# Mixed-weight hand-off between VectorE, ScalarE and TensorE: rounding, remainder and readiness counts per mixed pair

A Trainium2 kernel in raw Bass, reviewed for correctness before it was run.

## The reference

~~~python
import math
import jax
import jax.numpy as jnp
from jax import lax
import numpy as np
D_MODEL = 2048
BATCH = 1
SEQ = 256
DEPTH = 2
N_MIXERS = 2
N_ATTN_LAYERS = (DEPTH + 1) // 2
N_CONV_LAYERS = DEPTH // 2
HEAD_DIM = 128
N_HEADS = D_MODEL // HEAD_DIM
N_KV_HEADS = 4
N_REP = N_HEADS // N_KV_HEADS
IDX_HEADS = 16
IDX_DIM = 64
TOPK_MAX = 256
Q_BLOCK = 128
CONV_WIDTH = 3
FFN_HIDDEN = int(math.ceil(8 * D_MODEL / 3 / 256) * 256)
ROPE_THETA = 10000.0
RMS_EPS = 1e-6
Q_COLS = N_HEADS * HEAD_DIM
KV_COLS = N_KV_HEADS * HEAD_DIM
QI_COLS = IDX_HEADS * IDX_DIM
ATTN_IN_COLS = Q_COLS + 2 * KV_COLS + QI_COLS + IDX_DIM + IDX_HEADS
ATTN_SPLITS = (Q_COLS, Q_COLS + KV_COLS, Q_COLS + 2 * KV_COLS,
               Q_COLS + 2 * KV_COLS + QI_COLS, Q_COLS + 2 * KV_COLS + QI_COLS + IDX_DIM)
kernel_name = "hybrid_dsa_shortconv_swiglu"
def _rmsnorm(x, g):
    xf = x.astype(jnp.float32)
    y = xf * lax.rsqrt(jnp.mean(xf * xf, axis=-1, keepdims=True) + RMS_EPS)
    return (y * g.astype(jnp.float32)).astype(x.dtype)
def _rope_tables(seq_len, dim):
    inv_freq = 1.0 / (ROPE_THETA ** (jnp.arange(0, dim, 2, dtype=jnp.float32) / dim))
    ang = jnp.arange(seq_len, dtype=jnp.float32)[:, None] * inv_freq[None, :]
    return jnp.cos(ang)[None, :, None, :], jnp.sin(ang)[None, :, None, :]
def _rope(x, cos, sin):
    xf = x.astype(jnp.float32)
    x1, x2 = jnp.split(xf, 2, axis=-1)
    out = jnp.concatenate([x1 * cos - x2 * sin, x2 * cos + x1 * sin], axis=-1)
    return out.astype(x.dtype)
def _dsa_mixer(h, w_in, q_norm, k_norm, w_out):
    B, S, _ = h.shape
    proj = h @ w_in
    q, k, v, qi, ki, wi = jnp.split(proj, ATTN_SPLITS, axis=-1)
    q = q.reshape(B, S, N_HEADS, HEAD_DIM)
    k = k.reshape(B, S, N_KV_HEADS, HEAD_DIM)
    v = v.reshape(B, S, N_KV_HEADS, HEAD_DIM)
    qi = qi.reshape(B, S, IDX_HEADS, IDX_DIM)
    ki = ki.reshape(B, S, 1, IDX_DIM)
    cos_h, sin_h = _rope_tables(S, HEAD_DIM)
    cos_i, sin_i = _rope_tables(S, IDX_DIM)
    q = _rope(_rmsnorm(q, q_norm), cos_h, sin_h)
    k = _rope(_rmsnorm(k, k_norm), cos_h, sin_h)
    qi = _rope(qi, cos_i, sin_i)
    ki = _rope(ki, cos_i, sin_i)[:, :, 0, :]
    wi = wi * (IDX_HEADS ** -0.5 * IDX_DIM ** -0.5)
    topk = min(TOPK_MAX, S // 4)
    key_pos = jnp.arange(S)
    batch_idx = jnp.arange(B)[:, None, None]
    scale = HEAD_DIM ** -0.5
    def block(qb):
        start = qb * Q_BLOCK
        tq = start + jnp.arange(Q_BLOCK)
        qi_b = lax.dynamic_slice_in_dim(qi, start, Q_BLOCK, axis=1)
        wi_b = lax.dynamic_slice_in_dim(wi, start, Q_BLOCK, axis=1)
        q_b = lax.dynamic_slice_in_dim(q, start, Q_BLOCK, axis=1)
        rel = jax.nn.relu(jnp.einsum('bqhd,bsd->bqhs', qi_b, ki).astype(jnp.float32))
        idx_score = jnp.einsum('bqhs,bqh->bqs', rel, wi_b.astype(jnp.float32))
        causal = key_pos[None, None, :] <= tq[None, :, None]
        idx_score = jnp.where(causal, idx_score, -jnp.inf)
        _, sel = lax.top_k(idx_score, topk)
        k_sel = k[batch_idx, sel]
        v_sel = v[batch_idx, sel]
        q_g = q_b.reshape(B, Q_BLOCK, N_KV_HEADS, N_REP, HEAD_DIM)
        logits = jnp.einsum('bqgrd,bqkgd->bqgrk', q_g, k_sel).astype(jnp.float32) * scale
        valid = (sel <= tq[None, :, None])[:, :, None, None, :]
        p = jax.nn.softmax(jnp.where(valid, logits, -jnp.inf), axis=-1).astype(v.dtype)
        o = jnp.einsum('bqgrk,bqkgd->bqgrd', p, v_sel)
        return o.reshape(B, Q_BLOCK, N_HEADS * HEAD_DIM)
    o = lax.map(block, jnp.arange(S // Q_BLOCK))
    o = jnp.transpose(o, (1, 0, 2, 3)).reshape(B, S, N_HEADS * HEAD_DIM)
    return o @ w_out
def _shortconv_mixer(h, w_in, conv_w, w_out):
    proj = h @ w_in
    b_gate, c_gate, u = jnp.split(proj, 3, axis=-1)
    z = c_gate * u
    zp = jnp.pad(z, ((0, 0), (CONV_WIDTH - 1, 0), (0, 0)))
    y = conv_w[0] * zp[:, :-2] + conv_w[1] * zp[:, 1:-1] + conv_w[2] * zp[:, 2:]
    return (b_gate * y) @ w_out
def _swiglu(h, w_gate, w_up, w_down):
    return (jax.nn.silu(h @ w_gate) * (h @ w_up)) @ w_down
def setup_inputs(seed: int = 0) -> dict:
    key = jax.random.key(seed)
    ks = jax.random.split(key, 16)
    f32 = jnp.float32
    def w(k, shape, fan_in):
        return jax.random.normal(k, shape, f32) * (fan_in ** -0.5)
    def gain(k, shape):
        return 1.0 + 0.02 * jax.random.normal(k, shape, f32)
    na, nc = N_ATTN_LAYERS, N_CONV_LAYERS
    return {
        "x": jax.random.normal(ks[0], (BATCH, SEQ, D_MODEL), f32),
        "attn_norm": gain(ks[1], (na, D_MODEL)),
        "attn_w_in": w(ks[2], (na, D_MODEL, ATTN_IN_COLS), D_MODEL),
        "attn_q_norm": gain(ks[3], (na, HEAD_DIM)),
        "attn_k_norm": gain(ks[4], (na, HEAD_DIM)),
        "attn_w_out": w(ks[5], (na, N_HEADS * HEAD_DIM, D_MODEL), N_HEADS * HEAD_DIM),
        "conv_norm": gain(ks[6], (nc, D_MODEL)),
        "conv_w_in": w(ks[7], (nc, D_MODEL, 3 * D_MODEL), D_MODEL),
        "conv_w": w(ks[8], (nc, CONV_WIDTH, D_MODEL), CONV_WIDTH),
        "conv_w_out": w(ks[9], (nc, D_MODEL, D_MODEL), D_MODEL),
        "ffn_norm": gain(ks[10], (DEPTH, D_MODEL)),
        "ffn_w_gate": w(ks[11], (DEPTH, D_MODEL, FFN_HIDDEN), D_MODEL),
        "ffn_w_up": w(ks[12], (DEPTH, D_MODEL, FFN_HIDDEN), D_MODEL),
        "ffn_w_down": w(ks[13], (DEPTH, FFN_HIDDEN, D_MODEL), FFN_HIDDEN),
    }
def reference(x, attn_norm, attn_w_in, attn_q_norm, attn_k_norm, attn_w_out,
              conv_norm, conv_w_in, conv_w, conv_w_out,
              ffn_norm, ffn_w_gate, ffn_w_up, ffn_w_down):
    for i in range(DEPTH):
        j = i // N_MIXERS
        if i % N_MIXERS == 0:
            x = x + _dsa_mixer(_rmsnorm(x, attn_norm[j]), attn_w_in[j], attn_q_norm[j],
                               attn_k_norm[j], attn_w_out[j])
        else:
            x = x + _shortconv_mixer(_rmsnorm(x, conv_norm[j]), conv_w_in[j], conv_w[j], conv_w_out[j])
        x = x + _swiglu(_rmsnorm(x, ffn_norm[i]), ffn_w_gate[i], ffn_w_up[i], ffn_w_down[i])
    return x
_drawn_inputs = setup_inputs
def setup_inputs(seed=0):
    import zlib
    import numpy as np
    out = dict(_drawn_inputs(seed))
    spreads = {}
    factors = {'attn_q_norm': 8.0, 'attn_k_norm': 8.0, 'conv_norm': 2.828, 'ffn_norm': 3.277}
    for name, (base, spread) in spreads.items():
        noise = np.random.default_rng([zlib.crc32(name.encode()), seed]).standard_normal(out[name].shape)
        drawn = base * np.exp(spread * noise) if base else spread * noise
        out[name] = jnp.asarray(drawn.astype(out[name].dtype))
    for name, factor in factors.items():
        out[name] = (out[name] * factor).astype(out[name].dtype)
    return out
~~~

## The kernel before

This version passed the check below.

Parts that the change does not touch are left out, as marked.

~~~python
from contextlib import ExitStack
import numpy as np
import concourse.bass as bass
from concourse import mybir
from concourse.alu_op_type import AluOpType as ALU
ACT = mybir.ActivationFunctionType
F32 = mybir.dt.float32
F32R = mybir.dt.float32r
AX_X = mybir.AxisListType.X
P = 128
TOK = 256
D = 2048
KT = D // P
HEADS, KV, REP, HD = 16, 4, 4, 128
IH, ID = 16, 64
F = 5632
FT = F // P
TOPK = 64
EPS = 1e-6
RING = 4
DEEP = 8
SLOT = 1024
WIDE, NARROW = 512, 256
COLS = ((0, 128), (128, 384))
FILL = -3.0e38
TAKEN = -3.3e38
DROP = -1.0e30
S_KI = 0
S_QI = S_KI + 4
S_QKV = S_QI + 4 * 4
S_AO = S_QKV + KV * 12
S_GU0 = S_AO + 4 * 8
S_DN0 = S_GU0 + (FT // 4) * 16
S_CV = S_DN0 + 4 * 22
S_CO = S_CV + 4 * 24
S_GU1 = S_CO + 4 * 8
S_DN1 = S_GU1 + (FT // 4) * 16
S_END = S_DN1 + 4 * 22
BLOCKS = FT // 4
# ... lines 40 to 46 left out
def trunk(nc, x, attn_w_in, attn_w_out, conv_w_in, conv_w_out, w_gate, w_up, w_down,
          gains, head_gains, conv_taps, tables, mats, bounds, out):
    with ExitStack() as ctx:
        def sb(name, shape, dt=F32, stack=ctx):
            return stack.enter_context(nc.sbuf_tensor(name, shape, dt))
        def sem(name):
            return ctx.enter_context(nc.semaphore(name))
# ... lines 54 to 146 left out
        ps = ctx.enter_context(nc.psum_tensor("ps", [P, 8, 512], F32))
        COS_H, SIN_H, COS_I, SIN_I = (tab[:, i, :] for i in range(4))
        ps_heads = ps[:, 4:7, :].rearrange("p b c -> p (b c)")
        IDENT = mat[:, 0, :]
        MEAN_D, MEAN_H, ROT_H, ROT_I, DUP, DUP_ROT = (mat_a[:, i, :] for i in range(6))
# ... lines 152 to 283 left out
        X_BANKS = (2, 6)
        STREAM_BANKS = ((0, 2), (2, 4), (0, 2))
        QI_BANKS = ((0, 2), (2, 4))
        START_WIDTHS = (4 * (ID + IH), SLOT)
        ROW_BANKS = ((2, 3), (0, 1))
        P1, P2, P3, P4, P5, P6, P7, P8 = 0, 2, 4, 3, 1, 6, 7, 5
        MIXED_PAIRS = (2, 3, 5, 6)
        LAST_MIXED = (2, 5, 6)
        MOVED = 6
        FORM_PLACE = {3: 0, 6: 1, 2: 2, 5: 3}
        CONV_PLACE = {4: 0, 2: 1, 6: 2}
        MIXED_BY_CHUNK = tuple(tuple(kp for kp in MIXED_PAIRS if kp // 2 == j) for j in range(4))
        EVICTS = 6
        EVICT_NO = {P6: 1, P7: 2, P5: 4, P2: 5, P4: 5, P3: 6, P8: 6}
        DN_PAIRS = (6, 9, 12, 15, 18)
        TAIL_PAIRS = 3
        DOWN_SLOTS = (*((j // 2, j % 2) for j in range(FT - 2 * TAIL_PAIRS)),
                      *((kp, side) for side in range(2) for kp in range(FT // 2 - TAIL_PAIRS, FT // 2)))
        DOWN_EVICTS = 4
        CONV_FORMS = (4, 6, 2)
        FORM_SLOTS = (7, 13, 19, 25, 31)
        TAKE_SLOT = 41
        CONV_UNITS = 4
        LAYER_EVICTS = EVICTS * (BLOCKS + CONV_UNITS) + 2 * DOWN_EVICTS
        LAYER_UNITS = BLOCKS + 2 + CONV_UNITS
        CONV_PAIRS = ((4, 6), *((2, 4, 6),) * (CONV_UNITS - 1))
        CONV_MIXED = sum(map(len, CONV_PAIRS))
        FFN_MIXED, DN_MIXED = len(MIXED_PAIRS), len(DN_PAIRS)
        ALL_FFN_MIXED = (BLOCKS - 1) * FFN_MIXED + len(LAST_MIXED)
        LAYER_MIXED = ALL_FFN_MIXED + 2 * DN_MIXED + CONV_MIXED
        def mixed_of(i):
            return LAST_MIXED if isinstance(i, int) and i == BLOCKS - 1 else MIXED_PAIRS
        TURN_BANK, B_BANK, FFN_TURN = 0, 6, 6
        INDEX_SLOTS = 16
# ... lines 318 to 410 left out
        def _(pe):
# ... lines 412 to 651 left out
            def plain_slot(n, j, kp, side, pairs, operand, bank_free, p3_done=None):
                ends = kp == pairs - 1
                pe.wait_ge(lo_done, n + j + 1)
                for a, bank in enumerate(((P2, P4), (P3, P8))[side]):
                    if kp == 0:
                        bank_free(bank)
                    for kk in range(2):
                        mm = product(bank, half(operand, 2 * kp + kk, a), *half_slot(j % RING, kk),
                                     kp == 0 and kk == 0, ends and kk == 1)
                    if bank == P3 and p3_done is not None:
                        mm.then_inc(p3_done, 1)
                mm.then_inc(slot_used, 1)
            def mixed_pair(n, kp, mixed_pairs, count, operand, mixed_operand, bank_free):
                s = mixed_pairs.index(kp)
                first, last = s == 0, s == len(mixed_pairs) - 1
                k1, k2 = 2 * kp, 2 * kp + 1
                g, u = 2 * kp % RING, (2 * kp + 1) % RING
                if first:
                    for bank in (P1, P5):
                        bank_free(bank)
                pe.wait_ge(lo_done, n + 2 * kp + 1)
                product(P1, half(operand, k1, 0), *half_slot(g, 0), first, last)
                product(P2, half(operand, k2, 0), *half_slot(g, 1), False, False).then_inc(slot_used, 1)
                pe.wait_ge(lo_done, n + 2 * kp + 2)
                product(P3, mixed_operand(kp, s, 2), *half_slot(u, 1), False, False)
                product(P5, mixed_operand(kp, s, 0), *half_slot(u, 0), first, last).then_inc(slot_used, 1)
                if first:
                    bank_free(P6)
                    bank_free(P7)
                pe.wait_ge(t_ready, 2 * (count + s) + 1)
                product(P6, mixed_operand(kp, s, 1), t_hi[:, 2, :], t_lo[:, 2, :], first, last).then_inc(t_used, 1)
                pe.wait_ge(t_ready, 2 * (count + s) + 2)
                product(P4, half(operand, k2, 1), t_hi[:, 1, :], t_lo[:, 1, :], False, False)
                product(P7, mixed_operand(kp, s, 3), t_hi[:, 0, :], t_lo[:, 0, :], first, last).then_inc(t_used, 1)
            def evicted_of_ffn(layer, i, bank):
                if bank == P1:
                    pe.wait_ge(p1_taken, LAYER_UNITS * layer + i + 1)
                else:
                    pe.wait_ge(evicted, ffn_evicts(layer, i) + EVICT_NO[bank])
            def evicted_of_down(layer, u, bank):
                if bank == P1:
                    pe.wait_ge(p1_taken, LAYER_UNITS * layer + BLOCKS + u + 1)
                elif bank in (P5, P6, P7):
                    pe.wait_ge(evicted, down_evicts(layer, u) + EVICT_NO[bank])
                else:
                    columns_added = 2 * u + (1 if bank in (P2, P4) else 2)
                    if layer:
                        pe.wait_ge(out_ready, columns_added)
                    else:
                        pe.wait_ge(res_added, 4 + columns_added)
            def ffn(layer, first, q):
                def free_at_first(bank):
                    if bank in (P2, P4):
                        pe.wait_ge(res_added, 4 * q - 1)
                    elif bank in (P1, P5):
                        pe.wait_ge(res_added, 4 * q)
                    elif bank in (P6, P7):
                        pe.wait_ge(x_scaled, 16 * layer + 16)
                def body(i, first_time):
# ... lines 711 to 716 left out
                    for kp in range(KT // 2):
                        if first_time and kp % 2 == 0:
                            pe.wait_ge(xs_ready, 4 * q + kp // 2 + 1)
                        if kp in mixed_of(i):
                            last = isinstance(i, int) and i == BLOCKS - 1
                            if last and kp == MOVED:
                                pe.wait_ge(forms_moved, layer + 1)
                            mixed_pair(n, kp, mixed_of(i), LAYER_MIXED * layer + FFN_MIXED * i, xs,
                                       x_mixed_last if last else x_mixed, bank_free)
                        else:
# ... lines 727 to 736 left out
            def down(layer, first):
                blocks = BLOCKS * (layer + 1)
                for u in range(2):
# ... lines 740 to 752 left out
                    for j, (kp, side) in enumerate(DOWN_SLOTS):
                        if kp not in DN_PAIRS:
                            plain_slot(n, j, kp, side, FT // 2, hs, bank_free,
                                       half_made if u and layer and j == FT - 1 else None)
                        elif side == 0:
                            if u == 0:
                                pe.wait_ge(mixed_hidden_ready, DN_MIXED * layer + DN_PAIRS.index(kp) + 1)
                            mixed_pair(n, kp, DN_PAIRS, LAYER_MIXED * layer + ALL_FFN_MIXED + DN_MIXED * u, hs,
                                       hidden_mixed, bank_free)
                        if u == 0 and j == 2:
# ... lines 763 to 820 left out
        def _(act):
            def split(first, slots, per_loop=0, i=0, at=0, after_first=None):
                for j in range(at, at + slots):
# ... lines 824 to 828 left out
                    if first + j >= RING:
                        act.wait_ge(slot_used, n - (RING - 1))
                    nc.scalar.activation(w_hi[:, j % RING, :], stage[:, at, :], ACT.Copy).then_inc(hi_done, 1)
            def take_cross(banks, dst, n_done, sem_out, count=P):
                act.wait_ge(slot_used, n_done)
                b0, b1 = banks
                nc.scalar.activation(dst, ps[0:count, b0:b1, TOK:], ACT.Copy).then_inc(sem_out, 1)
            def stat(no):
                act.wait_ge(stat_made, no + 1)
# ... lines 838 to 845 left out
            def res_high(q, j, bank=TURN_BANK):
                act.wait_ge(res_turned, 4 * q + j + 1)
                for m in range(4):
                    k = 4 * j + m
                    nc.scalar.activation(xs[:, k, 0:TOK], ps[:, bank + m // 2, TOK * (m % 2):TOK * (m % 2 + 1)],
                                         ACT.Copy, scale=gain[:, q, k:k + 1]).then_inc(res_hi, 1)
            def forms_high(q, j):
                done = 4 * (q // 2) + j
                act.wait_ge(res_turned, 4 * q + j + 1)
                act.wait_ge(mixed_step, 4 * (FFN_MIXED * (q // 2) + sum(map(len, MIXED_BY_CHUNK[:j]))))
                act.wait_ge(xs_ready, 4 * q + j)
                for m in range(4):
                    k = 4 * j + m
                    nc.scalar.activation(scaled[:, m, :], ps[:, FFN_TURN + m // 2, TOK * (m % 2):TOK * (m % 2 + 1)],
                                         ACT.Copy, scale=gain[:, q, k:k + 1]).then_inc(x_scaled, 1)
                act.wait_ge(x_scaled, 4 * done + 4)
                nc.scalar.activation(xs[:, 4 * j:4 * j + 4, 0:TOK], scaled[:, :, :], ACT.Copy).then_inc(x_hi, 1)
            def mixed_x_high(q, kp):
                act.wait_ge(mixed_step, 4 * (FFN_MIXED * (q // 2) + MIXED_PAIRS.index(kp) + 1))
                nc.scalar.activation(sx[:, FORM_PLACE[kp], :, 0:P], mixed, ACT.Copy).then_inc(mixed_hi, 1)
            def take_root(q):
                act.wait_ge(ss_summed, q)
# ... lines 868 to 876 left out
            for j in range(4):
                res_high(0, j, X_BANKS[j % 2])
                for n in (2 * j, 2 * j + 1):
# ... lines 880 to 882 left out
                    w = START_WIDTHS[n % 2]
                    nc.scalar.activation(w_hi[:, n % RING, 0:w], stage[:, n % RING, 0:w], ACT.Copy).then_inc(hi_done, 1)
                if j == 0:
                    for dst, src in ((tab, tables), (mat_a, mats[:, 1:7, :]), (bound, bounds), (hgain, head_gains),
# ... lines 887 to 895 left out
            def ki_halves():
                act.wait_ge(slot_used, 7)
                nc.scalar.activation(cross[0:80, 0, :], ps[0:80, 4, TOK:], ACT.Copy).then_inc(ki_cross, 1)
            def weights_of_heads():
                act.wait_ge(ki_turned, 1)
                nc.scalar.activation(wt[:, :, :], ps[:, 5, 0:TOK].rearrange("p (a c) -> p a c", a=2)[:, :, ID:ID + IH],
                                     ACT.Copy, scale=IH ** -0.5 * ID ** -0.5).then_inc(wt_ready, 1)
            def qi_halves(i):
                act.wait_ge(qi_summed, i + 1)
# ... lines 905 to 915 left out
            def gain_k(g):
# ... lines 917 to 922 left out
                nc.scalar.activation(k_sq[:, :], raw[:, 0, :], ACT.Square).then_inc(k_squared, 1)
                nc.scalar.activation(k_gn[:, :], raw[:, 0, :], ACT.Copy, scale=hgain[:, 1:2]).then_inc(k_gained, 1)
            def gain_q(g, u):
                act.wait_ge(qkv_scaled, 3 * g + 2 + u)
                if u == 0 and isinstance(g, int):
                    act.wait_ge(qi_ready, 4)
                elif not isinstance(g, int) or g:
                    act.wait_ge(q_cos, g)
                    act.wait_ge(q_var, g)
                nc.scalar.activation(square[:, 2 * u:2 * u + 2, :], raw[:, 2 + 2 * u:4 + 2 * u, :],
                                     ACT.Square).then_inc(q_squared, 1)
                nc.scalar.activation(gated[:, 2 * u:2 * u + 2, :], raw[:, 2 + 2 * u:4 + 2 * u, :], ACT.Copy,
                                     scale=hgain[:, 0:1]).then_inc(q_gained, 1)
            def root_k(p):
                act.wait_ge(k_made, p + 1)
                nc.scalar.activation(k_rt[:, :], ps[:, 4, 0:TOK], ACT.Sqrt, bias=eps[:, 0:1]).then_inc(k_root, 1)
            def values(p):
                act.wait_ge(v_made, p + 1)
                nc.scalar.activation(vt[:, :, :], ps[:, 5, 0:TOK].rearrange("p (a c) -> p a c", a=2),
                                     ACT.Copy).then_inc(v_ready, 1)
            def root_q(p):
                act.wait_ge(q_var, p + 1)
# ... lines 945 to 953 left out
            def copy_pt(p):
                for a, (c0, c1) in enumerate(((0, 512), (512, 1536))):
                    act.wait_ge(pt_made, 2 * p + a + 1)
                    nc.scalar.activation(pt[:, c0:c1], ps_heads[:, c0:c1], ACT.Copy).then_inc(pt_copied, 1)
            def out_high(p):
                for a in range(2):
                    act.wait_ge(o_made, 2 * p + a + 1)
                    nc.scalar.activation(hs[:, bass.ds(4 * p, 4), a * P:(a + 1) * P],
                                         ps[:, 4 + a, :].rearrange("p (h q) -> p h q", h=4), ACT.Copy).then_inc(o_hi, 1)
            def kv_q01_steps(g):
                return {7: [lambda: qkv_halves(g, 0)],
# ... lines 965 to 971 left out
                    if j < RING:
                        act.wait_ge(v_loaded[j], 16 * g + 16)
                    split(S_QKV, 1, 12, g, j)
                    for step in steps.get(j, ()):
                        step()
            index_steps = {6: [ki_halves, lambda: stat(0)], 7: [lambda: qi_halves(0)], 9: [weights_of_heads],
                           11: [lambda: qi_halves(1)], 12: [lambda: relu(0)], 15: [lambda: qi_halves(2)]}
            steps_between(S_QI, INDEX_SLOTS - 4, {at - 4: some for at, some in index_steps.items()}, at=4)
            group(0, merged({0: [lambda: relu(1)], 3: [lambda: qi_halves(3)], 4: [lambda: relu(2)]},
                            kv_q01_steps(0), {7: [lambda: relu(3)]}))
            act.preload_act_table(ACT.Exp)
            with act.Fori(1, KV) as g:
                group(g, merged(head_steps(g - 1, (1, 3, 5, 8, 11)), kv_q01_steps(g), {11: [lambda: out_high(g - 1)]}))
            last_head_steps = merged(head_steps(KV - 1, (1, 1, 2, 5, 7)), {7: [lambda: out_high(KV - 1)]})
            def norm_steps(q, j):
                steps = {4: [lambda: res_square(q, j)], 6: [lambda: forms_high(q, j)]}
                forms = [lambda kp=kp: mixed_x_high(q, kp) for kp in MIXED_BY_CHUNK[j]]
                steps = merged(steps, {9 if j == 3 else 7: forms})
                return steps if j < 3 else merged(steps, {9: [lambda: take_root(q)]})
            def two_norm_steps(j):
                return {4: [lambda: res_square(2, j)], 5: [lambda: res_high(2, j, FFN_TURN)],
                        6: [lambda: res_square(2, j + 1)], 7: [lambda: res_high(2, j + 1, FFN_TURN)]}
            def take_p1(unit, n, mixed_pairs, count):
                act.wait_ge(slot_used, n + 2 * mixed_pairs[-1] + 1)
                act.wait_ge(t_ready, 2 * (count + len(mixed_pairs)))
                nc.scalar.activation(gate_rows[:, 0, :], ps[:, P1, :], ACT.Copy).then_inc(p1_taken, 1)
            def silu(layer, i, q):
                act.wait_ge(evicted, ffn_evicts(layer, i) + EVICT_NO[P4])
                for a in range(2):
                    nc.scalar.activation(gate_rows[:, a, :], gate_rows[:, a, :], ACT.Silu,
                                         scale=rs[:, q, a:a + 1]).then_inc(silu_done, 1)
            def hidden_high(units, fb):
                act.wait_ge(hid_turned, units + 1)
                nc.scalar.activation(hs[:, bass.ds(4 * fb, 4), 0:TOK],
                                     ps[:, FFN_TURN:FFN_TURN + 2, :].rearrange("p b (m t) -> p (b m) t", m=2),
                                     ACT.Copy).then_inc(hidden_hi, 1)
            def mixed_high(count):
                act.wait_ge(t_step, 2 * count + 1)
                if not isinstance(count, int) or count:
                    act.wait_ge(t_used, 2 * count - 1)
                nc.scalar.activation(t_hi[:, 2, :], t_raw[:, 2, :], ACT.Copy).then_inc(t_high, 1)
                act.wait_ge(t_step, 2 * count + 2)
                if not isinstance(count, int) or count:
                    act.wait_ge(t_used, 2 * count)
                nc.scalar.activation(t_hi[:, 0:2, :], t_raw[:, 0:2, :], ACT.Copy).then_inc(t_high, 1)
            def unit_slots(first, slots, mixed_pairs, count, steps, per_loop=0, i=0, between=None):
                for j in range(slots):
                    s = mixed_pairs.index(j // 2) if j // 2 in mixed_pairs else None
                    split(first, 1, per_loop, i, j, None if s is None or j % 2 == 0 else count + s + 1)
                    if s is not None and j % 2:
                        if s == 0 and between is not None:
                            between()
                        mixed_high(count + s)
                    for step in steps.get(j, ()):
                        step()
            def ffn(layer, first, q):
                def unit_steps(i):
                    unit = LAYER_UNITS * layer + i
                    count = LAYER_MIXED * layer + FFN_MIXED * i
                    return {0: [lambda: take_p1(unit, first + 16 * i, mixed_of(i), count)], 2: [lambda: silu(layer, i, q)]}
                def unit(i, steps, between=None):
                    unit_slots(first, 16, mixed_of(i), LAYER_MIXED * layer + FFN_MIXED * i, steps, 16, i, between)
                def move_forms():
                    act.wait_ge(hid_turned, BLOCKS * layer + last)
                    nc.scalar.activation(moved_forms[:, :, :], f32(sx[:, FORM_PLACE[MOVED], :, :]),
                                         ACT.Copy).then_inc(forms_moved, 1)
                def later_unit(i):
                    def between():
                        if isinstance(i, int):
                            move_forms()
                            act.wait_ge(forms_moved, layer + 1)
# ... lines 1043 to 1051 left out
            def hidden_forms_high(layer, s):
                act.wait_ge(slot_used, S_DN1 if layer else S_DN0)
                act.wait_ge(hidden_step, 4 * (DN_MIXED * layer + s) + 4)
                nc.scalar.activation(sh[:, 3 * s:3 * s + 3, 0:P], mixed_hidden[:, 0:3, :],
                                     ACT.Copy).then_inc(mixed_hidden_hi, 1)
                nc.scalar.activation(hs[:, 2 * DN_PAIRS[s], P:TOK], mixed_hidden[:, 3, :],
                                     ACT.Copy).then_inc(mixed_hidden_hi, 1)
            def down(layer, first, before):
                def count(u):
                    return LAYER_MIXED * layer + ALL_FFN_MIXED + DN_MIXED * u
                def take(u):
                    return lambda: take_p1(LAYER_UNITS * layer + BLOCKS + u, first + FT * u, DN_PAIRS, count(u))
# ... lines 1064 to 1072 left out
            def c_scale(i):
                act.wait_ge(evicted, conv_evicts(i) + EVICT_NO[P4])
                for a in range(2):
                    nc.scalar.activation(gate_rows[:, a, :], gate_rows[:, a, :], ACT.Copy,
                                         scale=rs[:, 2, a:a + 1]).then_inc(c_taken, 1)
            def conv_forms_high(s, kp):
                act.wait_ge(slot_used, S_CV)
                act.wait_ge(conv_step, 4 * s + 4)
                nc.scalar.activation(sx[:, CONV_PLACE[kp], :, 0:P], mixed_hidden, ACT.Copy).then_inc(conv_mixed_hi, 1)
            def b_take(i):
                act.wait_ge(slot_used, S_CV + 24 * i + 24)
                if i:
                    act.wait_ge(b_turned, i)
                for a in range(2):
                    nc.scalar.activation(b_rows[:, a, :], ps[:, B_BANK + a, :], ACT.Copy,
                                         scale=rs[:, 2, a:a + 1]).then_inc(b_taken, 1)
            def z_copy(i):
# ... lines 1090 to 1092 left out
                nc.scalar.activation(z[:, :, 2:TOK + 2],
                                     ps[:, TURN_BANK:TURN_BANK + 2, :].rearrange("p b (m t) -> p (b m) t", m=2),
                                     ACT.Copy).then_inc(z_copied, 1)
            def y_high(i):
                act.wait_ge(y_done, i + 1)
                nc.scalar.activation(hs[:, 4 * i:4 * i + 4, 0:TOK], y_full[:, :, :], ACT.Copy).then_inc(y_hi, 1)
            def b_steps(i):
                return {3: [lambda: b_take(i)], 6: [lambda: y_high(i)]}
# ... lines 1101 to 1119 left out
        def _(dve):
            tt = nc.vector.tensor_tensor
            def split(first, slots, per_loop=0, i=0, at=0):
                for j in range(at, at + slots):
                    n = first + per_loop * i + j
                    dve.wait_ge(hi_done, n + 1)
                    p = j % RING
                    tt(w_lo[:, p, :], stage[:, stage_at(first + j), :], f32(w_hi[:, p, :]), ALU.subtract).then_inc(lo_done, 1)
            def steps_between(first, slots, steps, per_loop=0, i=0, at=0):
                for j in range(slots):
# ... lines 1130 to 1134 left out
                nc.vector.tensor_reduce(ssum[:, 0, :], ss[:, 0, :, 0:2], AX_X, ALU.add).then_inc(stat_sum, 1)
                dve.wait_ge(stat_sum, 1)
                for a in range(2):
                    nc.vector.tensor_scalar(diag[:, a, :], IDENT, ssum[:, 0, a:a + 1], None,
                                            ALU.mult).then_inc(stat_sum, 1)
            def rstd_step(no):
                dve.wait_ge(stat_root, no + 1)
                nc.vector.reciprocal(rstd[:, :], rms[:, :]).then_inc(rstd_ready, 1)
            def res_low(q, j, bank=TURN_BANK):
                for m in range(4):
                    k = 4 * j + m
                    dve.wait_ge(res_hi, 8 * q + 4 * j + 2 * (m // 2) + 2)
                    ins = nc.vector.scalar_tensor_tensor(
                        xs[:, k, TOK:], ps[:, bank + m // 2, TOK * (m % 2):TOK * (m % 2 + 1)], gain[:, q, k:k + 1],
                        f32(xs[:, k, 0:TOK]), ALU.mult, ALU.subtract)
                ins.then_inc(xs_ready, 1)
            def forms_low(q, j):
                dve.wait_ge(x_hi, 4 * (q // 2) + j + 1)
                ins = tt(xs[:, 4 * j:4 * j + 4, TOK:], scaled[:, :, :], f32(xs[:, 4 * j:4 * j + 4, 0:TOK]), ALU.subtract)
                if j == 0:
                    ins.then_inc(xs_ready, 1)
            def mix_x(q, kp):
                s, j = MIXED_PAIRS.index(kp), kp // 2
                if j == 3:
                    dve.wait_ge(t_ready, 2 * (LAYER_MIXED * (q // 2) + 2))
                elif kp != MIXED_BY_CHUNK[j][0]:
                    dve.wait_ge(mixed_read, q // 2 + 1)
                m1 = 2 * kp % 4
                step = 4 * (FFN_MIXED * (q // 2) + s)
                a11, a21 = (scaled[:, m1, a * P:(a + 1) * P] for a in range(2))
                a12, a22 = (scaled[:, m1 + 1, a * P:(a + 1) * P] for a in range(2))
                tt(mixed[:, 0, :], a21, a22, ALU.add).then_inc(mixed_step, 1)
                dve.wait_ge(mixed_step, step + 1)
                tt(mixed[:, 1, :], mixed[:, 0, :], a11, ALU.subtract).then_inc(mixed_step, 1)
                dve.wait_ge(mixed_step, step + 2)
                tt(mixed[:, 2, :], a12, mixed[:, 1, :], ALU.subtract).then_inc(mixed_step, 1)
                tt(mixed[:, 3, :], a21, a11, ALU.subtract).then_inc(mixed_step, 1)
            def mixed_x_low(q, kp):
                s, j = MIXED_PAIRS.index(kp), kp // 2
                dve.wait_ge(mixed_hi, FFN_MIXED * (q // 2) + s + 1)
                at = FORM_PLACE[kp]
                ins = tt(sx[:, at, :, P:TOK], mixed, f32(sx[:, at, :, 0:P]), ALU.subtract)
                ins.then_inc(xs_ready if kp == MIXED_BY_CHUNK[j][-1] else mixed_read, 1)
                if j == 3:
                    dve.wait_ge(xs_ready, 4 * q + 4)
            def res_add(q, j, n_done):
                dve.wait_ge(slot_used, n_done)
                b = ROW_BANKS[j % 2][0]
                now = res[:, :, WIDE * j:WIDE * (j + 1)]
# ... lines 1184 to 1206 left out
            for j in range(4):
                res_low(0, j, X_BANKS[j % 2])
                for n in (2 * j, 2 * j + 1):
                    dve.wait_ge(hi_done, n + 1)
                    p, w = n % RING, START_WIDTHS[n % 2]
                    tt(w_lo[:, p, 0:w], stage[:, p, 0:w], f32(w_hi[:, p, 0:w]), ALU.subtract).then_inc(lo_done, 1)
            dve.wait_ge(in_small, 80)
            def ki_sum():
# ... lines 1215 to 1331 left out
            def out_low(p):
                tiles = bass.ds(4 * p, 4)
                for a in range(2):
                    dve.wait_ge(o_hi, 2 * p + a + 1)
                    tt(hs[:, tiles, TOK + a * P:TOK + (a + 1) * P], ps[:, 4 + a, :].rearrange("p (h q) -> p h q", h=4),
                       f32(hs[:, tiles, a * P:(a + 1) * P]), ALU.subtract).then_inc(o_read, 1)
            def kv_q01_steps(g):
                return {7: [lambda: qkv_sum(g, 0)], 11: [lambda: qkv_sum(g, 1)]}
# ... lines 1340 to 1363 left out
            def take_mixed(unit, count, at):
                dve.wait_ge(t_used, 2 * count)
                dve.wait_ge(p1_taken, unit + 1)
                tt(act_rows[:, 0, :], ps[:, P6, :], gate_rows[:, 0, :], ALU.add).then_inc(evicted, 1)
                dve.wait_ge(evicted, at + 1)
                tt(gate_rows[:, 1, :], ps[:, P7, :], act_rows[:, 0, :], ALU.add).then_inc(evicted, 1)
                dve.wait_ge(evicted, at + 2)
                tt(act_rows[:, 1, :], ps[:, P5, :], gate_rows[:, 1, :], ALU.subtract).then_inc(evicted, 1)
                tt(act_rows[:, 0, :], ps[:, P5, :], act_rows[:, 0, :], ALU.subtract).then_inc(evicted, 1)
            def take_gate(at, n):
                dve.wait_ge(slot_used, n + KT - 1)
                dve.wait_ge(evicted, at + 3)
                tt(gate_rows, gate_rows, ps[:, P2:P4 + 1, :], ALU.add).then_inc(evicted, 1)
            def take_up(at, n):
                dve.wait_ge(slot_used, n + KT)
                dve.wait_ge(evicted, at + 4)
                tt(act_rows, act_rows, ps[:, P3:P8 + 1, :], ALU.add).then_inc(evicted, 1)
            def hid(units, q, at):
                dve.wait_ge(evicted, at + 6)
                for a in range(2):
                    dve.wait_ge(silu_done, 2 * units + a + 1)
                    nc.vector.scalar_tensor_tensor(act_rows[:, a, :], act_rows[:, a, :], rs[:, q, a:a + 1],
                                                   gate_rows[:, a, :], ALU.mult, ALU.mult).then_inc(hid_made, 1)
            def hidden_low(units, fb):
                dve.wait_ge(hidden_hi, units + 1)
                tiles = bass.ds(4 * fb, 4)
                tt(hs[:, tiles, TOK:], ps[:, FFN_TURN:FFN_TURN + 2, :].rearrange("p b (m t) -> p (b m) t", m=2),
                   f32(hs[:, tiles, 0:TOK]), ALU.subtract).then_inc(hidden_ready, 1)
            def mix_weights(first, i, j, count):
                dve.wait_ge(loaded[stage_at(first + j)], landed(first + j, 16, i))
                dve.wait_ge(u1_added, 16 * (count + 1))
                u1, b22 = (stage[:, stage_at(first + j + 1), k * WIDE:(k + 1) * WIDE] for k in range(2))
                if not isinstance(count, int) or count:
                    dve.wait_ge(t_ready, 2 * count)
                tt(t_raw[:, 2, :], u1, b22, ALU.subtract).then_inc(t_step, 1)
            def mix_left(first, j, count):
                left = stage[:, stage_at(first + j), :].rearrange("p (k n) -> p k n", k=2)
                dve.wait_ge(t_step, 2 * count + 1)
                tt(t_raw[:, 0:2, :], left, bcast(t_raw[:, 2, :], 2), ALU.subtract).then_inc(t_step, 1)
            def mixed_low(count):
                dve.wait_ge(t_high, 2 * count + 1)
                tt(t_lo[:, 2, :], t_raw[:, 2, :], f32(t_hi[:, 2, :]), ALU.subtract).then_inc(t_ready, 1)
                dve.wait_ge(t_high, 2 * count + 2)
                tt(t_lo[:, 0:2, :], t_raw[:, 0:2, :], f32(t_hi[:, 0:2, :]), ALU.subtract).then_inc(t_ready, 1)
            def unit_slots(first, slots, mixed_pairs, count, steps, per_loop=0, i=0, ahead=None, between=None):
                for j in range(slots):
                    s = mixed_pairs.index(j // 2) if j // 2 in mixed_pairs else None
                    if s is not None and j % 2 == 0:
                        if s == 0 and ahead is not None:
                            ahead()
                        mix_weights(first, i, j, count + s)
                    split(first, 1, per_loop, i, j)
                    if s is not None and j % 2 == 0:
                        mix_left(first, j, count + s)
                    if s is not None and j % 2:
                        if s == 0 and between is not None:
                            between()
                        mixed_low(count + s)
                    for step in steps.get(j, ()):
                        step()
            def ffn(layer, first, q, before):
                done = BLOCKS * layer
                def unit_steps(i):
                    n = first + 16 * i
                    unit = LAYER_UNITS * layer + i
                    at = ffn_evicts(layer, i)
                    return {0: [lambda: take_mixed(unit, LAYER_MIXED * layer + FFN_MIXED * i + len(mixed_of(i)), at),
                                lambda: take_gate(at, n)],
                            1: [lambda: take_up(at, n)],
                            3: [lambda: hid(done + i, q, at)]}
                def unit(i, steps, ahead, between=None):
                    unit_slots(first, 16, mixed_of(i), LAYER_MIXED * layer + FFN_MIXED * i, steps, 16, i, ahead, between)
                def later_unit(i):
                    unit(i, unit_steps(i - 1), lambda: dve.wait_ge(hid_made, 2 * (done + i)),
# ... lines 1438 to 1444 left out
            def mix_hidden(layer, s):
# ... lines 1446 to 1455 left out
                dve.wait_ge(hidden_step, 4 * done + 1)
                tt(mixed_hidden[:, 1, :], mixed_hidden[:, 0, :], a11, ALU.subtract).then_inc(hidden_step, 1)
                dve.wait_ge(hidden_step, 4 * done + 2)
                tt(mixed_hidden[:, 2, :], a12, mixed_hidden[:, 1, :], ALU.subtract).then_inc(hidden_step, 1)
                tt(mixed_hidden[:, 3, :], a21, a11, ALU.subtract).then_inc(hidden_step, 1)
            def mixed_hidden_low(layer, s):
                k1 = 2 * DN_PAIRS[s]
                dve.wait_ge(mixed_hidden_hi, 2 * (DN_MIXED * layer + s) + 2)
                tt(sh[:, 3 * s:3 * s + 3, P:TOK], mixed_hidden[:, 0:3, :], f32(sh[:, 3 * s:3 * s + 3, 0:P]), ALU.subtract)
                tt(hs[:, k1, TOK + P:], mixed_hidden[:, 3, :], f32(hs[:, k1, P:TOK]),
                   ALU.subtract).then_inc(mixed_hidden_ready, 1)
            def down(layer, first, before):
                done = LAYER_MIXED * layer + ALL_FFN_MIXED
                part_done = out_ready if layer else res_added
                def columns(u, side):
# ... lines 1471 to 1511 left out
            def mix_conv(s, kp):
# ... lines 1513 to 1524 left out
                dve.wait_ge(conv_step, 4 * s + 1)
                tt(mixed_hidden[:, 1, :], mixed_hidden[:, 0, :], a11, ALU.subtract).then_inc(conv_step, 1)
                dve.wait_ge(conv_step, 4 * s + 2)
                tt(mixed_hidden[:, 2, :], a12, mixed_hidden[:, 1, :], ALU.subtract).then_inc(conv_step, 1)
                tt(mixed_hidden[:, 3, :], a21, a11, ALU.subtract).then_inc(conv_step, 1)
            def conv_forms_low(s, kp):
                dve.wait_ge(conv_mixed_hi, s + 1)
                at = CONV_PLACE[kp]
                tt(sx[:, at, :, P:TOK], mixed_hidden, f32(sx[:, at, :, 0:P]), ALU.subtract).then_inc(conv_mixed_ready, 1)
            def conv_taps(i, t):
                dve.wait_ge(z_copied, i + 1)
# ... lines 1536 to 1555 left out
            def conv_low(i):
                dve.wait_ge(y_hi, i + 1)
                tt(hs[:, 4 * i:4 * i + 4, TOK:], y_full[:, :, :], f32(hs[:, 4 * i:4 * i + 4, 0:TOK]),
                   ALU.subtract).then_inc(y_ready, 1)
            def b_steps(i):
                return {0: [lambda: conv_taps(i, 1)], 1: [lambda: conv_taps(i, 2)], 5: [lambda: conv_gate(i)],
# ... lines 1562 to 1666 left out
def kernel(x, attn_norm, attn_w_in, attn_q_norm, attn_k_norm, attn_w_out, conv_norm, conv_w_in, conv_w,
# ... lines 1668 to 1687 left out
    args = [nc.dram_tensor(k, v.shape, mybir.dt.from_np(v.dtype), kind="ExternalInput").ap() for k, v in arrays.items()]
    out = nc.dram_tensor("out", (TOK, D), F32, kind="ExternalOutput").ap()
# ... lines 1690 to 1693 left out
~~~

## The change

Each mixed pair of weight slots forms three combined weight rows in `t_raw`, splits them into a high part `t_hi` and a low part `t_lo`, and feeds them to three products. The split used to run in two pieces, row 2 first and rows 0 and 1 afterwards, each with its own semaphore step. The change does all three rows with one ScalarE copy and one VectorE subtract, which saves two instructions and several waits per pair. `t_high` and `t_ready` therefore advance by one per pair instead of two, and their waits are rescaled.

~~~diff
--- before.py
+++ after.py
@@ -677,11 +677,10 @@
                 product(P5, mixed_operand(kp, s, 0), *half_slot(u, 0), first, last).then_inc(slot_used, 1)
                 if first:
                     bank_free(P6)
                     bank_free(P7)
-                pe.wait_ge(t_ready, 2 * (count + s) + 1)
+                pe.wait_ge(t_ready, count + s + 1)
                 product(P6, mixed_operand(kp, s, 1), t_hi[:, 2, :], t_lo[:, 2, :], first, last).then_inc(t_used, 1)
-                pe.wait_ge(t_ready, 2 * (count + s) + 2)
                 product(P4, half(operand, k2, 1), t_hi[:, 1, :], t_lo[:, 1, :], False, False)
                 product(P7, mixed_operand(kp, s, 3), t_hi[:, 0, :], t_lo[:, 0, :], first, last).then_inc(t_used, 1)
             def evicted_of_ffn(layer, i, bank):
                 if bank == P1:
@@ -992,9 +991,9 @@
                 return {4: [lambda: res_square(2, j)], 5: [lambda: res_high(2, j, FFN_TURN)],
                         6: [lambda: res_square(2, j + 1)], 7: [lambda: res_high(2, j + 1, FFN_TURN)]}
             def take_p1(unit, n, mixed_pairs, count):
                 act.wait_ge(slot_used, n + 2 * mixed_pairs[-1] + 1)
-                act.wait_ge(t_ready, 2 * (count + len(mixed_pairs)))
+                act.wait_ge(t_ready, count + len(mixed_pairs))
                 nc.scalar.activation(gate_rows[:, 0, :], ps[:, P1, :], ACT.Copy).then_inc(p1_taken, 1)
             def silu(layer, i, q):
                 act.wait_ge(evicted, ffn_evicts(layer, i) + EVICT_NO[P4])
                 for a in range(2):
@@ -1005,16 +1004,12 @@
                 nc.scalar.activation(hs[:, bass.ds(4 * fb, 4), 0:TOK],
                                      ps[:, FFN_TURN:FFN_TURN + 2, :].rearrange("p b (m t) -> p (b m) t", m=2),
                                      ACT.Copy).then_inc(hidden_hi, 1)
             def mixed_high(count):
-                act.wait_ge(t_step, 2 * count + 1)
-                if not isinstance(count, int) or count:
-                    act.wait_ge(t_used, 2 * count - 1)
-                nc.scalar.activation(t_hi[:, 2, :], t_raw[:, 2, :], ACT.Copy).then_inc(t_high, 1)
                 act.wait_ge(t_step, 2 * count + 2)
                 if not isinstance(count, int) or count:
                     act.wait_ge(t_used, 2 * count)
-                nc.scalar.activation(t_hi[:, 0:2, :], t_raw[:, 0:2, :], ACT.Copy).then_inc(t_high, 1)
+                nc.scalar.activation(t_hi[:, :, :], t_raw[:, :, :], ACT.Copy).then_inc(t_high, 1)
             def unit_slots(first, slots, mixed_pairs, count, steps, per_loop=0, i=0, between=None):
                 for j in range(slots):
                     s = mixed_pairs.index(j // 2) if j // 2 in mixed_pairs else None
                     split(first, 1, per_loop, i, j, None if s is None or j % 2 == 0 else count + s + 1)
@@ -1155,9 +1150,9 @@
                     ins.then_inc(xs_ready, 1)
             def mix_x(q, kp):
                 s, j = MIXED_PAIRS.index(kp), kp // 2
                 if j == 3:
-                    dve.wait_ge(t_ready, 2 * (LAYER_MIXED * (q // 2) + 2))
+                    dve.wait_ge(t_ready, LAYER_MIXED * (q // 2) + 2)
                 elif kp != MIXED_BY_CHUNK[j][0]:
                     dve.wait_ge(mixed_read, q // 2 + 1)
                 m1 = 2 * kp % 4
                 step = 4 * (FFN_MIXED * (q // 2) + s)
@@ -1393,19 +1388,17 @@
                 dve.wait_ge(loaded[stage_at(first + j)], landed(first + j, 16, i))
                 dve.wait_ge(u1_added, 16 * (count + 1))
                 u1, b22 = (stage[:, stage_at(first + j + 1), k * WIDE:(k + 1) * WIDE] for k in range(2))
                 if not isinstance(count, int) or count:
-                    dve.wait_ge(t_ready, 2 * count)
+                    dve.wait_ge(t_ready, count)
                 tt(t_raw[:, 2, :], u1, b22, ALU.subtract).then_inc(t_step, 1)
             def mix_left(first, j, count):
                 left = stage[:, stage_at(first + j), :].rearrange("p (k n) -> p k n", k=2)
                 dve.wait_ge(t_step, 2 * count + 1)
                 tt(t_raw[:, 0:2, :], left, bcast(t_raw[:, 2, :], 2), ALU.subtract).then_inc(t_step, 1)
             def mixed_low(count):
-                dve.wait_ge(t_high, 2 * count + 1)
-                tt(t_lo[:, 2, :], t_raw[:, 2, :], f32(t_hi[:, 2, :]), ALU.subtract).then_inc(t_ready, 1)
-                dve.wait_ge(t_high, 2 * count + 2)
-                tt(t_lo[:, 0:2, :], t_raw[:, 0:2, :], f32(t_hi[:, 0:2, :]), ALU.subtract).then_inc(t_ready, 1)
+                dve.wait_ge(t_high, count + 1)
+                tt(t_lo[:, :, :], t_raw[:, :, :], f32(t_hi[:, :, :]), ALU.subtract).then_inc(t_ready, 1)
             def unit_slots(first, slots, mixed_pairs, count, steps, per_loop=0, i=0, ahead=None, between=None):
                 for j in range(slots):
                     s = mixed_pairs.index(j // 2) if j // 2 in mixed_pairs else None
                     if s is not None and j % 2 == 0:
~~~

## The check

The check is the build for the chip, then a run in the instruction-level simulator with its race detector on. The run must end, and the outputs must be finite and agree with the reference within bounds. The ways it can end:

A. it passes
B. a data race: two accesses to the same memory (SBUF, PSUM or DRAM) that nothing orders, a PSUM bank conflict among them
C. a semaphore race: a wait that different increments can meet, or an increment or clear that is not ordered with a wait and can change what the wait sees
D. deadlock or hang: instructions wait on each other for ever, whether the build finds the cycle, the simulator stops, or the run times out
E. NaN or inf turns up in an output or on the way
F. wrong values: finite, but they differ from the reference by more than the check allows
G. a read of memory that was never written or still holds another tile's data, or an access out of bounds
H. the build refuses the kernel: no space, an operand or instruction that the hardware rules do not allow, or a check of the builder such as low-precision accumulation
I. the chip stops the program with an error

## The review, before the run

The main risk is a count that no longer matches, so the semaphores come first.

**Increments per pair.**
- `t_step` still gets two: `mix_weights` and `mix_left`.
- `t_used` still gets two: the P6 and P7 products.
- `t_high` and `t_ready` now get one each.
- `mixed_high` waits for `t_step` at `2 * count + 2` and `t_used` at `2 * count`, which are the right scales for the unchanged pair.
- `mixed_low` waits for `t_high` at `count + 1`.
- `mixed_pair` waits for `t_ready` at `count + s + 1`.
- `take_mixed` keeps `t_used` at `2 * count`, which is still correct.

**Global numbering.** `ALL_FFN_MIXED` is 10*4+3 = 43, the down part is 2*5 = 10, and the conv part is 2+3*3 = 11. `LAYER_MIXED` is therefore 64.
- Layer 1 starts with `t_ready` at 64. `mix_x(3, 6)` waits for 64+2 = 66, which is the second pair of its first unit. It was 132 under the old scale.
- In layer 0 the same wait is 2, where it was 4.
- `take_p1` for FFN unit 0 waits for 0+4. Unit 10 has count 40 and three pairs, so it waits for 43.
- The down units start at 43 and 48 and wait for 48 and 53.

All of these are reached exactly by the new single increments.

**`t_raw` reuse.** VectorE overwrites row 2 in `mix_weights` after `dve.wait_ge(t_ready, count)`. That means the previous `mixed_low` has finished reading all rows. That `mixed_low` waited for `t_high`, so ScalarE's read is finished too. `mix_left` writes rows 0 and 1 later in the same queue. The waits in `mix_x` and `mixed_x_low` for the last chunk suggest that `mixed` shares this memory. The new wait still means two complete pairs.

**`t_hi` and `t_lo` reuse.** ScalarE writes all of `t_hi` only after `t_used` reaches `2 * count`, when P6, P4 and P7 of the previous pair have read both buffers. VectorE's `t_lo` write follows through `t_high`. The dropped wait at `2 * count - 1` is weaker than the one kept. On TensorE, one wait ahead of P6 covers P4 and P7, because it now means every row is ready.

**`gate_rows`.** `take_p1` waits for the last `t_ready` of the unit, which follows the earlier `hid`. VectorE waits for `hid_made` ahead of the first `mix_weights` of a later unit, so the last pair's single increment still implies that.

**Deadlock.** `mixed_high` now waits for `mix_left` and the previous P7 before it writes row 2. Neither depends on the current pair's `t_high` or `t_ready`:
- `mix_left` follows the even slot's split.
- Of `t_high` and `t_ready`, the previous P7 waits only for the previous pair's `t_ready`.

Both waits existed in the same place before, for the second piece. P6 now needs all rows, but VectorE makes them without any result from P6. No cycle appears.

**First trip and loops.** For count 0 the guards skip the previous-pair waits. Inside a `Fori`, count is an expression and the waits take it directly, as `act.wait_ge(q_cos, g)` already does.

**Shapes and numerics.** `t_hi[:, :, :]` and `t_raw[:, :, :]` are three rows of 512. Rows 0 to 1 and row 2 were already used with the same dtypes. The subtraction is element by element, so the values are identical. Each row is written by `mix_weights` or `mix_left` before it is read. The PSUM banks and accumulation flags are untouched.

**Least trusted place.** The parts not shown deserve the least trust, notably the opening of `mix_hidden` and `mix_conv`, the loaders and the conv driver. A remaining wait there on `t_ready` or `t_high` in the old scale would ask for about twice the available count and hang. The visible evidence is against it. `mixed_hidden_low` and `conv_forms_low` have no closing wait like the one `mixed_x_low` uses for shared memory. The `after_first` argument of `split` is applied before `mixed_high`, so it cannot sensibly mean this pair's `t_ready`.

Chances: A 0.85, B 0.04, C 0.02, D 0.06, E 0.005, F 0.01, G 0.005, H 0.01, I 0.00.

Forecast: A

## The result

The version passed the check. It also gave the right result on a Trainium2 chip.

## Which parts matter

Each of these was run through the same check:

- the change without its part at lines 681 to 683 (from `pe.wait_ge(t_ready, 2 * (count + s) + 1)`) of the kernel before: deadlocked ("DeadlockException: Deadlock detected! / simulate(): machine quiescent with 50 timeline(s) still parked — deadlock: /   core 0 I-11603: parked on SemWait { wait: SyncWait { sync_type: semaphore, id: 134, ant_name: Some("t_high"), wait_mode: sem_ge_imm, wait_value: Some(2), wait_reg: None }, receive_overhead_ns: 7 }")
- the change without its part at lines 1009 to 1012 (from `act.wait_ge(t_step, 2 * count + 1)`) of the kernel before: failed with a data race ("RaceCondition: Single-core race (core 0) / READ(t_raw) without proper synchronization with prior op WRITE(t_raw) which is DVE instruction #371, but this READ is only synchronized with DVE instructions through #369. / Prior Instruction I-11676 : DVE TensorTensor wait:S[t_step]>=1 out=[dt.float32@t_raw_set:[[1536, 128], [1, 1024]]] in=[dt.float32@stage_set+4096:[[8192, 128], [1, 1024]], dt.float32@t_raw_set+1024:[[1536, 128], [0, 2], [1, 512]]] op=AluOpType.subtract  update:S[t_step]++1")
- the change without its part at lines 1397 to 1407 (from `dve.wait_ge(t_ready, 2 * count)`) of the kernel before: read memory that it had not written, or went out of bounds ("RuntimeError: Attempt to read data for sbuf tensor t_lo (id: 24) accessed memory that's potentially conflicting with /   - sums (line 51, ")

## Why

The version holds because the producer and every shown consumer of `t_high` and `t_ready` moved to one step per pair together. The merged operations also wait for the later of the two old conditions.

**Counts.** `mixed_high` and `mixed_low` now add one each per pair. `mixed_pair` waits for `count + s + 1`, `mix_weights` for `count`, `take_p1` for `count + len(mixed_pairs)`, and `mix_x` for `LAYER_MIXED * (q // 2) + 2`. `t_step` and `t_used` still get two per pair, and their waits keep the factor two.

**TensorE wait.** With the old waits restored on TensorE only, the run deadlocked.
- For the first pair (`count + s` = 0), TensorE passes `t_ready` at 1 and issues P6. It then stands at the wait for 2, ahead of P4 and P7.
- In the ScalarE queue, `mixed_high(1)` stands at `t_used` 2, ahead of its copy. The second increment of `t_used` is on P7.
- In the VectorE queue, `mixed_low(1)` stands at `t_high` 2, ahead of the subtract that would bring `t_ready` to 2.

So TensorE waits for VectorE, VectorE for ScalarE, and ScalarE for TensorE. The message prints only the `t_high` wait for 2; the other two places are read from the code.

**`t_raw` before it is split.** `mix_left` writes rows 0 and 1 and `mixed_low` reads them, both on VectorE. What orders them is `t_step` at `2 * count + 2`, the ScalarE copy, then `t_high` at `count + 1`.

With the old first half of `mixed_high` put back, `t_high` rises once after row 2 alone. The run then reported a race with the write that waits for `t_step` at 1. That write is `mix_left` at count 0, since 2*0+1 = 1.

The printed numbers fit the VectorE order `mix_weights`, one `split` subtract, `mix_left` as #369, #370, #371. The reader is not printed. `mixed_low` fits, because the full ScalarE copy still waits for `t_step` at 2. Program order on VectorE did not satisfy the detector. The Trainium skill, "VectorE: DVE Perf Modes", likewise says that the drain after a VectorE operation does not make a same-engine read after write safe. Its measured cases had no operation between the two, and one intervening operation removed the stale read; here the odd slot's `split` subtract stands between.

**`t_lo` before the products.** `pe.wait_ge(t_ready, count + s + 1)` now covers P6, P4 and P7, so one increment must mean all three rows. With the old VectorE lines restored, the first increment comes after row 2 only. TensorE may then go on to rows 0 and 1. That run stopped on a read of `t_lo` that conflicted with `sums`. That P4 made the read is inferred.

**Reuse.** ScalarE overwrites `t_hi` after `act.wait_ge(t_used, 2 * count)`, which needs the previous pair's P7. P4 has no increment, but it is issued before P7. The Trainium skill, "TensorE: Matmul & The Clock Gate", says matmuls complete in program order. VectorE overwrites `t_lo` only after the following `t_high`. `t_raw` is overwritten after `t_ready` at `count`, which follows its readers: `mix_left`, the ScalarE copy and the `mixed_low` subtract. The dropped wait at `2 * count - 1` is implied by the one that remains.

**Values.** Copy and subtract act element by element on the same rows and dtypes, so joining them changes no result.

**Not settled.** The `take_p1` and `mix_x` edits were not left out in any run. For unit 0, the old `take_p1` would ask for 8 while the unit's four pairs give 4. If ScalarE's left-out call passes `unit_steps(i - 1)` as VectorE's does, it sits at slot 0 of unit 1, ahead of the ScalarE work for the next pairs, so a hang is the likely outcome (not run). For `mix_x` the outcome depends on lines left out (not run). The passing run shows that no wait in the left-out lines asks for more than the new counts supply.

## On a chip

A simulator pass leaves open whether the real engines, with their own timing, see complete data at each hand-off; the chip run reported above gave the right result, but does not by itself show that every order is enforced. This rests on that result and on the Trainium skill, "VectorE: DVE Perf Modes", which reports stale same-engine reads on trn2 between two consecutive VectorE operations with no semaphore between them.

## The review in hindsight

The forecast was right. The deciding step was the per-pair inventory: "`t_step` still gets two" and "`t_high` and `t_ready` now get one each", followed by real numbers through `LAYER_MIXED` = 64. The three leave-out runs failed at three of the places it had checked: the TensorE wait, the ScalarE split and the VectorE split.

One gap is real. The review lists the waits of `mixed_high` and `mixed_low` as counts and treats the overwrite of `t_raw` by the next pair, but it does not join those waits into the order of `mixed_low`'s read after `mix_left`; there it says only that "Each row is written by `mix_weights` or `mix_left` before it is read." For `mixed_low`, program order on one engine was not enough for the detector in the second run. The needed chain was visible: `act.wait_ge(t_step, 2 * count + 2)`, then the copy, then `dve.wait_ge(t_high, count + 1)`.

The passing run closed its main reservation, a wait in the old scale among the lines left out.

## What to carry to other kernels

When two steps of a hand-off become one, list every producer and every waiter of the semaphore on all engines and rescale them together; here each of the three parts left alone in the old scale broke the kernel, in three different ways. Check that the single remaining increment comes after the last of the pieces it now stands for. Off TensorE, do not count on program order within one engine for a read after a write: where no explicit drain stands between the two, follow the semaphore chain, even when it runs through another engine.
